# A change to a kernel

A Trainium2 kernel in raw Bass. Each change is traced through the code before it is run; then its result is given, and at the end why.

## The inputs

From the reference program:

~~~python
D_MODEL = 2048
BATCH = 1
SEQ = 256
DEPTH = 1
CHUNK = 64
N_META = 16
LEAD_PAD = CHUNK - N_META
Q_BLOCK = 128
MIX_WIDTH = D_MODEL
RET_WIDTH = MIX_WIDTH // 2
MLA_WIDTH = MIX_WIDTH - RET_WIDTH
RET_HEADS = 8
RET_HEAD_DIM = RET_WIDTH // RET_HEADS
MLA_HEADS = 8
MLA_V_DIM = MLA_WIDTH // MLA_HEADS
MLA_NOPE_DIM = 128
MLA_ROPE_DIM = 64
Q_LORA = 512
KV_LORA = 256
MLA_QK_DIM = MLA_NOPE_DIM + MLA_ROPE_DIM
D_FF = 4 * D_MODEL
ROPE_BASE = 10000.0
EPS = 1e-6
IN_SIZES = [RET_WIDTH, RET_WIDTH, RET_WIDTH, RET_WIDTH, Q_LORA, KV_LORA, MLA_ROPE_DIM]
IN_WIDTH = int(sum(IN_SIZES))
IN_SPLITS = [int(v) for v in np.cumsum(IN_SIZES)[:-1]]
kernel_name = "hymba_retention_mla_streaming_block"
_drawn_inputs = setup_inputs
def setup_inputs(seed: int = 0) -> dict:
    key = jax.random.key(seed)
    ks = jax.random.split(key, 16)
    f32 = jnp.float32
    def w(k, shape, fan_in):
        return jax.random.normal(k, shape, f32) * (fan_in ** -0.5)
    def gain(k, shape):
        return 1.0 + 0.02 * jax.random.normal(k, shape, f32)
    return {
        "x": jax.random.normal(ks[0], (BATCH, SEQ, D_MODEL), f32),
        "meta_tokens": jax.random.normal(ks[1], (N_META, D_MODEL), f32),
        "norm_mix_g": gain(ks[2], (DEPTH, D_MODEL)),
        "w_in": w(ks[3], (DEPTH, D_MODEL, IN_WIDTH), D_MODEL),
        "ret_out_g": gain(ks[4], (DEPTH, RET_WIDTH)),
        "q_norm_g": gain(ks[5], (DEPTH, Q_LORA)),
        "w_uq": w(ks[6], (DEPTH, Q_LORA, MLA_HEADS * MLA_QK_DIM), Q_LORA),
        "kv_norm_g": gain(ks[7], (DEPTH, KV_LORA)),
        "w_uk": w(ks[8], (DEPTH, KV_LORA, MLA_HEADS * MLA_NOPE_DIM), KV_LORA),
        "w_uv": w(ks[9], (DEPTH, KV_LORA, MLA_HEADS * MLA_V_DIM), KV_LORA),
        "mla_out_g": gain(ks[10], (DEPTH, MLA_WIDTH)),
        "w_o": w(ks[11], (DEPTH, MIX_WIDTH, D_MODEL), MIX_WIDTH),
        "norm_mlp_g": gain(ks[12], (DEPTH, D_MODEL)),
        "w_up": w(ks[13], (DEPTH, D_MODEL, D_FF), D_MODEL),
        "w_down": w(ks[14], (DEPTH, D_FF, D_MODEL), D_FF),
        "final_norm_g": gain(ks[15], (D_MODEL,)),
    }
def setup_inputs(seed=0):
    import zlib
    import numpy as np
    out = dict(_drawn_inputs(seed))
    spreads = {}
    factors = {'ret_out_g': 8.0,
     'q_norm_g': 4.841,
     'kv_norm_g': 3.386,
     'mla_out_g': 4.997,
     'norm_mlp_g': 3.66,
     'final_norm_g': 2.751}
    for name, (base, spread) in spreads.items():
        noise = np.random.default_rng([zlib.crc32(name.encode()), seed]).standard_normal(out[name].shape)
        drawn = base * np.exp(spread * noise) if base else spread * noise
        out[name] = __import__('jax').numpy.asarray(drawn.astype(out[name].dtype))
    for name, factor in factors.items():
        out[name] = (out[name] * factor).astype(out[name].dtype)
    return out
~~~

## The kernel

This version passes the check below. Parts that the changes do not touch are left out, as marked.

~~~python
from contextlib import ExitStack
import numpy as np
import concourse.bass as bass
from concourse import mybir
F32 = mybir.dt.float32
F32R = mybir.dt.float32r
ALU = mybir.AluOpType
ACT = mybir.ActivationFunctionType
AX = mybir.AxisListType
P = 128
D = 2048
FRAMES = 256
META = 16
TOK = META + FRAMES
CHUNK = 64
HEADS = 8
HD = 128
NOPE, ROPE = 128, 64
QL, KVL = 512, 256
DFF = 8192
EPS = 1e-6
KT = D // P
W = KT * P
RAWS = 4
PLAN = [("kv", 0), ("kv", 1), *(("cq", k) for k in range(QL // P)), ("kr", 0), ("V", 0)]
for h in range(HEADS):
    PLAN += [("M", h // 2)] * (h % 2 == 0) + [("gate", h - 1)] * (h > 0) + [("q", h), ("k", h), ("v", h)]
PLAN += [("gate", HEADS - 1)]
CHUNK_OF = {name: c for c, name in enumerate(PLAN)}
BLOCK_OF = {name: b for b, name in enumerate(n for n in PLAN if n[0] not in "VM")}
# ... lines 31 to 38 stand in the diff
GROUP = 512
GROUPS = D // GROUP
PER_CHUNK = W // GROUP
HALF_D = SEG // 2
C_SEG = SEG + 2 * HALF_D
# ... lines 44 to 54 left out
PAIR_CHUNKS = [C_MLP + s * C_SEG + SEG + d for s in range(SEGS) for d, (kind, _) in enumerate(down_mix(s)) if kind == "pair"]
PAIR_OF = {c: i for i, c in enumerate(PAIR_CHUNKS)}
# ... lines 57 to 62 stand in the diff
M_R, M_K = 2 * QL, 3 * QL
K_ID, K_CEN, K_ONE, K_DIST, K_MASK, K_LG, K_COSR, K_SINR, K_COSM, K_SINM, K_EPS, K_SEL, K_TAIL = (
    0, 128, 256, 384, 896, 1312, 1320, 1592, 1864, 2136, 2432, 2433, 2435)
K_END = 2437
G_MIX, G_Q, G_KV, G_RET, G_MLA, G_MLP, G_FIN = 0, 16, 20, 22, 30, 38, 54
G_END = 70
# ... lines 69 to 76 left out
mla_s_ps mla_s mla_max mla_exp mla_inv mla_p pt_ps pt_m pt_f mla_o_ps mla_o mla_sq mla_ss mla_ss_ps mla_sd
mla_rstd mla_a mla_hi mla_lo
# ... lines 79 to 85 stand in the diff
w_0a w_0b w_0c w_1a w_1c part_hi part_lo""".split()
def hymba_block(nc, w_in, w_o, w_up, w_down, x_all, x_frames, gains_in, consts_in, gfin_in, out):
    ctx = ExitStack()
    with ctx:
        sem = {n: ctx.enter_context(nc.semaphore(n)) for n in EVENTS}
# ... lines 91 to 95 left out
        def place(name, shape, dt=F32):
            t = nc.alloc_sbuf_tensor_at(name, [P] + shape, dt, offset=here[0])
            size = 4
            for n in shape:
                size *= n
            here[0] += (size + 31) // 32 * 32
            return t
        raw = [place(f"raw{i}", [W]) for i in range(RAWS)]
        hi = [place(f"hi{i}", [W], F32R) for i in range(2)]
        lo = [place(f"lo{i}", [W], F32R) for i in range(2)]
        xs_at = here[0]
        xs = place("xs", [KT, 2 * TOK], F32R)
        hid_at = here[0]
        hid = place("hid", [2 * HEADS, 2 * TOK], F32R)
# ... lines 110 to 118 left out
        gate = place("gate", [FRAMES])
# ... lines 120 to 123 left out
        res = place("res", [TILES, D])
        half_at = here[0]
        half_b = [place(f"half_b{i}", [FRAMES]) for i in range(2)]
        gains = place("gains", [G_END])
# ... lines 128 to 130 left out
        rstdx = place("rstdx", [TOK])
        sum_sq = place("sum_sq", [FRAMES])
# ... lines 133 to 138 stand in the diff
        ones_r = place("ones_r", [P], F32R)
        mu = place("mu", [3])
        assert here[0] <= nc.sbuf_usable_end
        here[0] = hid_at + 2 * KT * TOK * 4
        mla_o = place("mla_o", [HEADS, FRAMES])
# ... lines 144 to 149 left out
        probs = place("probs", [SCORES])
        assert here[0] <= rest_at
# ... lines 152 to 158 stand in the diff
        x_sq = place("x_sq", [KT, TOK])
        here[0] = hid_at + HEADS * 2 * TOK * 4
# ... lines 161 to 174 left out
        pt_m = place("pt_m", [P])
# ... lines 176 to 190 left out
        gfin = place("gfin", [D])
# ... lines 192 to 212 left out
        fin_sq = place("fin_sq", [GROUP])
        here[0] = rstdx_at
        fin_ss = place("fin_ss", [TILES, GROUPS])
        fin_pre = place("fin_pre", [TILES])
# ... lines 217 to 222 left out
        def bank(name):
# ... lines 224 to 230 stand in the diff
        center = consts[:, K_CEN:K_CEN + P]
        ones = consts[:, K_ONE:K_ONE + P]
# ... lines 233 to 238 left out
        eps = consts[:, K_EPS:K_EPS + 1]
# ... lines 240 to 245 left out
        def gain(col):
            return gains[:, bass.ds(col, 1)]
# ... lines 248 to 262 left out
        def _(sp):
            def load(src, c, more=0):
                if c >= RAWS:
                    before = c - (RAWS_MLP if c >= C_MLP + RAWS_MLP else RAWS)
                    sp.wait_ge(sem["lo_ready"], 2 * before + 2 + 2 * more)
                    if before in PAIR_OF:
                        sp.wait_ge(sem["t_4"], PAIR_OF[before] + 1)
                sp.dma_start(raw[raw_of(c)][:], src).then_inc(raw_landed[raw_of(c)], 16)
# ... lines 271 to 288 left out
            sp.dma_start(consts[:], consts_in).then_inc(sem["consts_landed"], 16)
            load(w_in[6], 6)
            load(w_in[7], 7)
# ... lines 292 to 305 stand in the diff
                    load(w_up[SEG * s + j], c0 + j)
                for d in range(2 * HALF_D):
                    load(w_down[2 * HALF_D * s + d], c0 + SEG + d)
                    if s == SEGS - 1 and d == HALF_D:
                        sp.wait_ge(sem["chunk_used"], 2 * (c0 + SEG))
                        sp.dma_start(gfin[:], gfin_in).then_inc(sem["gfin"], 16)
# ... lines 312 to 315 left out
            sp.dma_start(out[:, 1, 0:ACT_SCALED], res[:, 1, 0:ACT_SCALED]).then_inc(sem["stored"], 16)
            sp.wait_ge(sem["fin_dve"], 4)
            sp.dma_start(out[:, 1, ACT_SCALED:], res[:, 1, ACT_SCALED:]).then_inc(sem["stored"], 16)
            sp.wait_ge(sem["stored"], 48)
        @block.tensor
# ... lines 321 to 327 stand in the diff
                    if n % 8 == 0:
                        pe.wait_ge(sem["lo_ready"], 2 * c + n // 8 + 1 + 2 * more)
                    if n == 0 and first and b >= 2:
                        pe.wait_ge(sem["acc_read"], b - 1 + bmore)
                    if ready is not None:
                        ready(k)
                    wh = hi[c % 2][:, k * P:k * P + P]
                    wl = lo[c % 2][:, k * P:k * P + P]
                    end = last and n == KT - 1
                    if end:
                        mm(a[:, FRAMES:], wl, hi_of(k), False, False)
# ... lines 339 to 346 stand in the diff
                return xs[:, k, META:TOK]
            def inside(steps):
                return lambda k: steps[k]() if k in steps else None
# ... lines 350 to 356 left out
            def narrow(name, ready=None):
                c, b = CHUNK_OF[name], BLOCK_OF[name]
                for k in range(KT):
                    if k % 8 == 0:
                        pe.wait_ge(sem["lo_ready"], 2 * c + k // 8 + 1)
                    if k == 0:
                        pe.wait_ge(sem["acc_read"], b - 1)
                    if ready is not None:
                        ready(k)
                    m = narrow_step(c, k, b)
                    if k % 8 == 7:
                        m.then_inc(sem["chunk_used"], 1)
# ... lines 369 to 376 left out
                        m.then_inc(sem["chunk_used"], 1)
                for c in range(2):
                    pe.wait_ge(sem["lo_ready"], 2 * c + 2)
# ... lines 380 to 384 left out
                            m.then_inc(sem["chunk_used"], 1)
                    m.then_inc(sem["chunk_used"], 1)
# ... lines 387 to 395 left out
                pe.wait_ge(sem["lo_ready"], 2 * c + 1)
# ... lines 397 to 403 left out
                m.then_inc(sem["chunk_used"], 1)
                pe.wait_ge(sem["lo_ready"], 2 * c + 2)
# ... lines 406 to 419 left out
                pe.wait_ge(sem["lo_ready"], 2 * c + 2)
# ... lines 421 to 444 left out
                                m.then_inc(sem["chunk_used"], 1)
# ... lines 446 to 453 left out
                pe.wait_ge(sem["mla_o"], h)
# ... lines 455 to 474 left out
                pe.wait_ge(sem["pt_m"], 2 * h + 2)
# ... lines 476 to 480 left out
                   True).then_inc(sem["mla_o_ps"], 1)
# ... lines 482 to 485 left out
                pe.wait_ge(sem["acc_read"], BLOCK_OF["v", g] + 1)
                pe.wait_ge(sem["qn_lo"], p + 1)
                if g:
                    pe.wait_ge(sem["ret_sd"], g)
# ... lines 490 to 504 left out
                   True).then_inc(sem["ret_o_ps"], 1)
            def ret_var(g):
                pe.wait_ge(sem["ones_r"], 1)
                pe.wait_ge(sem["ret_sq_hi"], g + 1)
                pe.wait_ge(sem["ret_sq_lo"], g + 1)
                mm(ps_y[:, 0:FRAMES], ones_r[:], sq_lo[:], True, False)
                mm(ps_y[:, 0:FRAMES], ones_r[:], sq_hi[:], False, True).then_inc(sem["var_ps"], 1)
# ... lines 512 to 528 left out
                mm(ps_kn[:, 0:FRAMES], ones, sum_sq[:]).then_inc(sem["mla_ss_ps"], 1)
            for h in range(HEADS):
# ... lines 531 to 546 left out
                if early:
                    mla_values(h)
                else:
# ... lines 550 to 589 stand in the diff
                elif s == SEGS - 1 and n % 2 == 0:
# ... lines 591 to 593 left out
                else:
                    assert t == 0
# ... lines 596 to 607 stand in the diff
                def mixed_act(n):
# ... lines 609 to 611 left out
                pe.wait_ge(sem["lo_ready"], 2 * c + 1)
# ... lines 613 to 620 left out
                pe.wait_ge(sem["lo_ready"], 2 * c + 2)
# ... lines 622 to 625 left out
                    pe.wait_ge(sem["acc_read"], B_MLP + SEG * (s + 1))
# ... lines 627 to 629 left out
            def quad_chunk(s, c, q, banks, firsts, lasts):
                for j in range(PER_CHUNK):
                    if j % 2 == 0:
                        pe.wait_ge(sem["lo_ready"], 2 * c + j // 2 + 1)
# ... lines 634 to 636 left out
                    if j % 2 == 1:
                        m.then_inc(sem["chunk_used"], 1)
            for s in range(SEGS):
                c0, b0 = C_MLP + s * C_SEG, B_MLP + s * SEG
                def m_parts(k):
                    pe.wait_ge(sem["m_lo"], k + 1)
# ... lines 643 to 656 stand in the diff
                    kind, n = mixes[d]
# ... lines 658 to 678 left out
                            pe.wait_ge(sem["lo_ready"], 2 * c + j // 2 + 1)
# ... lines 680 to 683 left out
        def _(act):
            def copy(o, i):
                return act.activation(o, i, ACT.Copy)
            def split_hi(c, part, more=0):
                if c >= C_END:
                    return
                if part == 0:
                    act.wait_ge(raw_landed[raw_of(c)], 16 * landings(c) + 4 * more)
                act.wait_ge(sem["chunk_used"], 2 * (c - 2) + part + 1 + 2 * more)
                if c in PAIR_OF and part == 1:
                    act.wait_ge(sem["t_2"], PAIR_OF[c] + 1)
                copy(halves(hi, c, part), raw_half(c, part)).then_inc(sem["hi_ready"], 1)
                if c in PAIR_OF and part == 1:
                    act.wait_ge(sem["t_4"], PAIR_OF[c] + 1)
                    act.wait_ge(sem["t_used"], PAIR_OF[c])
                    copy(t_hi[:], t_raw[:]).then_inc(sem["t_hi"], 1)
            def b_copy(c, w, more=0):
                act.wait_ge(sem["chunk_used"], 2 * c + 2 + 2 * more)
                return copy(half_b[w % 2][:], acc_of[0][:, FRAMES:]).then_inc(sem["half_b"], 1)
            acc_of = [None]
            def wide_block(c, b, w, more=0, ahead=True):
                acc_of[0] = acc[b % 2]
                if ahead:
                    split_hi(c + 2, 0, more)
                b_copy(c, w, more)
                if ahead:
                    split_hi(c + 2, 1, more)
            act.dma_start(gains[:], gains_in).then_inc(sem["gains_landed"], 16)
            act.dma_start(x_in[:, 0:2, :], x_all[:, 0:2, :]).then_inc(x_part[0], 16)
            act.wait_ge(sem["meta_pad"], 1)
# ... lines 714 to 721 left out
                                   scale=gain(G_MIX + k)).then_inc(sem["x_hi"], 1)
# ... lines 723 to 746 left out
            act.wait_ge(sem["acc_read"], 2)
# ... lines 748 to 751 left out
                act.wait_ge(sem["acc_read"], BLOCK_OF["cq", k] + 1)
# ... lines 753 to 773 left out
                act.wait_ge(sem["chunk_used"], 2 * c + 2)
                copy(plain[:], a[:, 0:TOK])
                copy(swapped_[0:64, :], a[64:128, 0:TOK])
                copy(swapped_[64:128, :], a[0:64, 0:TOK]).then_inc(sem["acc_read"], 1)
# ... lines 778 to 804 left out
                act.wait_ge(sem["chunk_used"], 2 * c + 2)
# ... lines 806 to 812 left out
                act.wait_ge(sem["acc_read"], BLOCK_OF["q", h] + 1)
# ... lines 814 to 824 left out
            def mla_turned(h):
                act.wait_ge(sem["pt_ps"], h + 1)
                for n in range(2):
                    act.activation(pt_m[0:2 * META, n * CHUNK:(n + 1) * CHUNK], ps_v[0:2 * META, CHUNK:P], ACT.Identity,
                                   scale=consts[0:2 * META, K_TAIL + n:K_TAIL + n + 1]).then_inc(sem["pt_m"], 1)
            def mla_square(h):
                act.wait_ge(sem["mla_o"], h + 1)
                act.activation(t2[:], mla_o[:, h, :], ACT.Square).then_inc(sem["mla_sq"], 1)
            def ret_decay(g):
                if g:
                    act.wait_ge(sem["ret_s"], 2 * g)
# ... lines 836 to 841 stand in the diff
            def ret_root(g):
                act.wait_ge(sem["var_ps"], g + 1)
                act.activation(z[:], ps_y[:, 0:FRAMES], ACT.Sqrt, bias=eps, scale=1.0 / HD).then_inc(sem["ret_sd"], 1)
            def ret_round(g):
                act.wait_ge(sem["ret_a"], g + 1)
                copy(hid[:, g, META:TOK], cen[:]).then_inc(sem["ret_hi"], 1)
            def gate_exp(g):
                act.wait_ge(sem["gate_z"], g + 1)
                act.activation(gate[:], gate_z[:], ACT.Exp, scale=-1.0).then_inc(sem["gate_exp"], 1)
            for h in range(HEADS):
# ... lines 852 to 873 left out
                if early:
                    mla_square(h)
                    split_hi(CHUNK_OF["v", h] + 2, 0)
# ... lines 877 to 887 stand in the diff
            acc_of[0] = acc[BLOCK_OF[LAST] % 2]
            def mla_round(k):
# ... lines 890 to 922 stand in the diff
            def read_out(s, g, names):
                for name in names:
                    copy(kept_of(g, name), prod[name][:]).then_inc(sem["p_read"], 1)
            def square(g, t):
# ... lines 927 to 931 left out
                    act.wait_ge(sem["fin_ss"], TILES * g + t)
                act.activation(fin_sq[:], res[:, t, g * GROUP:(g + 1) * GROUP], ACT.Square,
                               accum_out=fin_ss[:, t, g:g + 1]).then_inc(sem["fin_ss"], 1)
            for s in range(SEGS):
                c0, b0, w0 = C_MLP + s * C_SEG, B_MLP + s * SEG, W_MLP + s * SEG
                for j in range(SEG):
                    n = SEG * s + j
                    pair = (j - PLAIN) // 2
                    acc_of[0] = acc[(b0 + j) % 2]
# ... lines 941 to 951 stand in the diff
                        act.activation(sq[:], r[:], ACT.Square).then_inc(sem["up_sq"], 1)
                        act.activation(act_p[:, slot, 0:FRAMES], r[:], ACT.Square).then_inc(sem["up_hi"], 1)
                    elif s == SEGS - 1:
                        if pair == 0:
                            act.wait_ge(sem["merged"], 2 * STEPS * s)
                        act.activation(t2[:], r[:], ACT.Square).then_inc(sem["up_sq"], 1)
                        act.activation(act_x[:, pair, 0:FRAMES], r[:], ACT.Square).then_inc(sem["up_hi"], 1)
# ... lines 959 to 966 stand in the diff
                    split_hi(c + 2, 0)
                    if d == 0:
                        sums_hi(PAIRS * s + PAIRS - 1)
                    if kind == "second" and n == QUADS - 1:
                        act.wait_ge(sem["chunk_used"], 2 * c + 2)
# ... lines 972 to 976 left out
                        act.wait_ge(sem["chunk_used"], 2 * c + 2)
# ... lines 978 to 992 left out
                act.wait_ge(sem["fin_ss"], TILES * (GROUPS - 1) + t + 1)
                act.wait_ge(sem["fin_pre"], 3)
# ... lines 995 to 1000 left out
        def _(dve):
            def tt(o, a, b, op):
                return dve.tensor_tensor(o, a, b, op)
            def split_lo(c, part, more=0):
                if c >= C_END:
                    return
                p = PAIR_OF.get(c)
                if p is not None:
                    u = raw[raw_of(c)][:].rearrange("p (j f) -> p j f", j=PER_CHUNK)
                    t_of = t_raw[:].rearrange("p (j f) -> p j f", j=3)
                if p is not None and part == 0:
                    dve.wait_ge(raw_landed[raw_of(c)], 16 * landings(c))
                    if p:
                        dve.wait_ge(sem["t_lo"], p)
                    tt(t_of[:, 0:2, :], u[:, 1:3, :], u[:, 2:4, :], ALU.subtract).then_inc(sem["t_31"], 1)
                    dve.wait_ge(sem["t_31"], p + 1)
                    tt(u[:, 2, :], u[:, 1, :], t_of[:, 1, :], ALU.subtract).then_inc(sem["t_2"], 1)
                if p is not None and part == 1:
                    dve.wait_ge(sem["t_2"], p + 1)
                    tt(t_of[:, 2, :], u[:, 0, :], u[:, 2, :], ALU.subtract).then_inc(sem["t_4"], 1)
                dve.wait_ge(sem["hi_ready"], 2 * c + part + 1 + 2 * more)
                tt(halves(lo, c, part), raw_half(c, part), halves(hi, c, part).bitcast(F32),
                   ALU.subtract).then_inc(sem["lo_ready"], 1)
                if p is not None and part == 1:
                    dve.wait_ge(sem["t_hi"], p + 1)
                    tt(t_lo[:], t_raw[:], t_hi[:].bitcast(F32), ALU.subtract).then_inc(sem["t_lo"], 1)
            def sum_ab(o, b, w, wmore=0):
                dve.wait_ge(sem["half_b"], w + 1 + wmore)
                return tt(o, acc[b % 2][:, 0:FRAMES], half_b[w % 2][:], ALU.add)
            def x_rest(k):
                dve.wait_ge(sem["x_hi"], k + 1)
# ... lines 1032 to 1045 left out
                dve.wait_ge(sem["chunk_used"], 2 * c + 2)
                dve.tensor_copy(ckv[:, c, :], acc[c % 2][:, 0:TOK]).then_inc(sem["acc_read"], 1)
# ... lines 1048 to 1124 left out
            dve.wait_ge(sem["acc_read"], BLOCK_OF["kr", 0] + 1)
# ... lines 1126 to 1153 left out
                    dve.wait_ge(sem["chunk_used"], 2 * CHUNK_OF["V", 0] + 2)
# ... lines 1155 to 1195 left out
                dve.wait_ge(sem["acc_read"], BLOCK_OF["k", h] + 1)
# ... lines 1197 to 1204 left out
                dve.wait_ge(sem["chunk_used"], 2 * c + 2)
                tt(rv[:], acc[b % 2][:, 0:TOK], rstdx[:], ALU.mult).then_inc(sem["acc_read"], 1)
# ... lines 1207 to 1233 left out
                dve.wait_ge(sem["mla_o_ps"], h + 1)
                dve.tensor_copy(mla_o[:, h, :], ps_qn[:, 0:FRAMES]).then_inc(sem["mla_o"], 1)
# ... lines 1236 to 1260 left out
            def ret_norm(g):
                dve.wait_ge(sem["gate_exp"], g + 1)
                dve.wait_ge(sem["ret_sd"], g + 1)
                dve.scalar_tensor_tensor(out=gate[:], in0=gate[:], scalar=1.0, in1=z[:], op0=ALU.add,
                                         op1=ALU.mult).then_inc(sem["gate_den"], 1)
                dve.wait_ge(sem["gate_den"], g + 1)
                dve.reciprocal(r[:], gate[:]).then_inc(sem["ret_inv"], 1)
                dve.wait_ge(sem["ret_inv"], g + 1)
                dve.wait_ge(sem["gate"], g + 1)
                dve.scalar_tensor_tensor(out=cen[:], in0=cen[:], scalar=gain(G_RET + g), in1=r[:], op0=ALU.mult,
                                         op1=ALU.mult).then_inc(sem["ret_a"], 1)
            def ret_rest(g):
                dve.wait_ge(sem["ret_hi"], g + 1)
                tt(hid[:, g, TOK + META:], cen[:], hid[:, g, META:TOK].bitcast(F32), ALU.subtract).then_inc(sem["ret_lo"], 1)
# ... lines 1275 to 1277 left out
                sum_ab(gate_z[:], BLOCK_OF["gate", g], HALF_OF["gate", g]).then_inc(sem["acc_read"], 1)
# ... lines 1279 to 1310 left out
            def mla_scale(k):
                tt(mla_o[:, k, :], mla_o[:, k, :], rstd[:], ALU.mult).then_inc(sem["mla_a"], 1)
            def mla_rest(k):
                dve.wait_ge(sem["mla_hi"], k + 1)
                dve.scalar_tensor_tensor(out=hid[:, HEADS + k, TOK + META:], in0=mla_o[:, k, :], scalar=gain(G_MLA + k),
                                         in1=hid[:, HEADS + k, META:TOK].bitcast(F32), op0=ALU.mult,
# ... lines 1317 to 1358 stand in the diff
                   act_w[:, n % PAIRS, 0, P:].bitcast(F32), ALU.subtract).then_inc(sem["s_lo"], 1)
            def mixed_acts(n):
                a0, a1, b0_, b1 = t2[:, 0:P], t2[:, P:], sq[:, 0:P], sq[:, P:]
                tt(sums[:, 0, :], a1, b1, ALU.add).then_inc(sem["s_sum"], 1)
                tt(sums[:, 2, :], a0, a1, ALU.subtract).then_inc(sem["s_sum"], 1)
# ... lines 1364 to 1399 left out
            def group_gain(g):
                dve.wait_ge(sem["gfin"], 16)
                dve.wait_ge(sem["fin_ss"], TILES * (g + 1))
                for t in range(TILES):
                    part = res[:, t, g * GROUP:(g + 1) * GROUP]
                    tt(part, part, gfin[:, g * GROUP:(g + 1) * GROUP], ALU.mult).then_inc(sem["fin_g"], 1)
            merges = 0
            for s in range(SEGS):
                c0, b0, w0 = C_MLP + s * C_SEG, B_MLP + s * SEG, W_MLP + s * SEG
                for j in range(SEG):
                    n = SEG * s + j
                    pair = (j - PLAIN) // 2
# ... lines 1412 to 1417 stand in the diff
                    if j > PLAIN and j % 2 == 0:
                        sums_lo(PAIRS * s + pair - 1)
                    dve.wait_ge(sem["acc_read"], b0 + j + 1)
# ... lines 1421 to 1435 left out
                    if s and j < PLAIN:
                        for _ in range((2, 2, 1, 2, 2, 1, 2, 2)[j]):
                            merge(merges)
# ... lines 1439 to 1445 stand in the diff
                    if d == 0:
                        sums_lo(PAIRS * s + PAIRS - 1)
                    split_lo(c + 2, 1)
                    if kind == "second" and n == QUADS - 1:
                        dve.wait_ge(sem["chunk_used"], 2 * c + 2)
# ... lines 1451 to 1458 left out
                            dve.wait_ge(sem["chunk_used"], 2 * c + 2)
# ... lines 1460 to 1465 left out
                dve.tensor_reduce(fin_pre[:, t:t + 1], fin_ss[:, t, 0:GROUPS - 1], AX.X, ALU.add).then_inc(sem["fin_pre"], 1)
            dve.wait_ge(sem["fin_pre"], 2)
            dve.tensor_scalar(fin_pre[:], fin_pre[:], 1.0 / D, EPS, ALU.mult, ALU.add).then_inc(sem["fin_pre"], 1)
# ... lines 1469 to 1482 left out
        def _(pool):
            def tt(o, a, b, op):
                return pool.tensor_tensor(o, a, b, op)
            pool.memset(sum_sq[:], 0.0).then_inc(sem["meta_pad"], 1)
            def q_cos(h):
                pool.wait_ge(sem["acc_read"], BLOCK_OF["q", h] + 1)
                tt(rq[:], zq[:], cos_r[:, META:], ALU.mult).then_inc(sem["rq_cos"], 1)
            def k_cos(h):
                pool.wait_ge(sem["acc_read"], BLOCK_OF["k", h] + 1)
# ... lines 1492 to 1504 left out
            for h in range(HEADS):
# ... lines 1506 to 1510 left out
                k_cos(h)
# ... lines 1512 to 1529 stand in the diff
    c[:, K_ID:K_ID + P] = np.eye(P)
    c[:, K_CEN:K_CEN + P] = np.eye(P) - 1.0 / P
# ... lines 1532 to 1563 left out
def blocks(w):
    k, n = w.shape
    return w.reshape(k // P, P, n // P, P).transpose(2, 1, 0, 3).reshape(n // P, P, k)
# ... lines 1567 to 1571 left out
def kernel(x, meta_tokens, norm_mix_g, w_in, ret_out_g, q_norm_g, w_uq, kv_norm_g, w_uk, w_uv, mla_out_g, w_o,
# ... lines 1573 to 1602 left out
    frames = rows(a(x)[0].T)
    tokens = np.concatenate([rows(a(meta_tokens).T), frames], 2)
# ... lines 1605 to 1613 stand in the diff
    aps = {n: nc.dram_tensor(n, v.shape, mybir.dt.from_np(v.dtype), kind="ExternalInput").ap() for n, v in ins.items()}
    aps["out"] = nc.dram_tensor("out", (P, TILES, D), F32, kind="ExternalOutput").ap()
# ... lines 1616 to 1618 left out
~~~

## The check

Each version is built for the chip and then run in the instruction-level simulator with its race detector on. The run must end, and the outputs must be finite and agree with the reference within bounds. A version can fail by a data race, a semaphore race, a deadlock, NaN or inf, wrong values, a read of memory that it has not written, or a refusal by the build. The simulator fills memory that was never written with NaN and refuses most reads of bytes that still belong to an earlier tile. The race detector takes semaphore waits and drains, with what follows from them, as order. Queue order serves between TensorE's matmuls and transposes, except in the row-tile case below; on another engine it does not order a compute instruction's write after an earlier compute instruction's read, whatever the distance. It also counts as data races, when nothing orders them, two engines on one PSUM bank and 32-partition quadrant, reads included; two matmuls from different row tiles of one tiling mode into one bank and quadrant; and two Pool instructions in which different Q7 cores both read or both write the same 16 partitions, the cores being counted from each operand's start partition. A wait on an engine's compute instruction covers its earlier compute instructions. Most reads of SBUF or PSUM bytes last written under another tensor's name are refused, padding included.

## Change 1, to the kernel above

~~~diff
--- before.py
+++ after.py
@@ -31,8 +31,8 @@
 HALF_OF = {name: w for w, name in enumerate(n for n in PLAN if n[0] in ("cq", "q", "gate"))}
 LAST = ("gate", HEADS - 1)
 C_GATE7 = CHUNK_OF[LAST]
-C_WO, B_WO, W_WO = len(PLAN), len(BLOCK_OF), len(HALF_OF)
-C_MLP, B_MLP, W_MLP = C_WO + KT, B_WO + KT, W_WO + KT
+C_WO = len(PLAN)
+C_MLP, B_MLP, W_MLP = C_WO + KT, len(BLOCK_OF), len(HALF_OF)
 SEGS = 4
 SEG = DFF // P // SEGS
 TILES = FRAMES // P
@@ -57,6 +57,8 @@
 READ_ORDER = ("p2", "p6", "p1", "p7", "p5", "p4", "p3")
 STEPS = 7
 WO_ORDER = [*range(HEADS - 1), *range(HEADS, 2 * HEADS), HEADS - 1]
+WO_ALL = KT // 2
+WO_PARTS = (KT - WO_ALL) // PER_CHUNK
 PIECES = ((0, 0, 2), (0, 2, 4), (1, 0, 4), (0, 4, 8), (1, 4, 8))
 X_PARTS = ((0, 2), (2, 4), (4, 8), (8, 12), (12, 16))
 ACT_SCALED = 1024
@@ -79,7 +81,7 @@
 rq_sw rq_cos rq_sin rq_ready rk_cos rk_sin rk_ready decay ret_s_ps ret_y_ps ret_s ret_v
 ret_o_ps cen ret_mu ones_r ret_sq ret_sq_hi ret_sq_lo var_ps ret_sd ret_inv ret_a ret_hi ret_lo
 gate_z gate_exp gate_den gate
-x_back wo_res ht_ps ht gfin m_hi m_lo h_sq h_ss h_ss_ps h_sd h_rstd
+x_back wo_ps h_sum ht_ps ht gfin m_hi m_lo h_sq h_ss h_ss_ps h_sd h_rstd
 up_r up_sq up_hi up_lo s_sum s_hi s_lo t_31 t_2 t_4 t_hi t_lo t_used p_read p8_read merged
 dn_ps dn_h fin_ss fin_g fin_pre fin_sd fin_rstd fin_act fin_dve stored
 gains_landed consts_landed table_in
@@ -133,6 +135,7 @@
         rstd = place("rstd", [FRAMES])
         sq_at = here[0]
         sq = place("sq", [FRAMES])
+        diag = sq
         z = place("z", [FRAMES])
         r = place("r", [FRAMES])
         t2 = place("t2", [FRAMES])
@@ -152,7 +155,6 @@
         here[0] = hid_at + (2 * KT * TOK + HEADS * FRAMES) * 4
         decay = place("decay", [D_END])
         ret_v = place("ret_v", [3 * P])
-        h_res = place("h_res", [KT, FRAMES])
         assert here[0] <= rest_at
         here[0] = hid_at
         x_in = place("x_in", [KT, TOK])
@@ -224,7 +226,7 @@
             return ctx.enter_context(nc.psum_tensor(name, [P, 512], F32))
         acc = [bank(f"acc{i}") for i in range(2)]
         ps_qn, ps_qr, ps_kn, ps_v, ps_x, ps_y = (bank(n) for n in ("ps_qn", "ps_qr", "ps_kn", "ps_v", "ps_x", "ps_y"))
-        turned = (ps_qn, ps_qr)
+        wo_acc = ((ps_qn, ps_kn), (ps_v, acc[(BLOCK_OF[LAST] + 1) % 2]), (ps_qr, acc[BLOCK_OF[LAST] % 2]), (ps_x, ps_y))
         prod = {"p1": ps_qr, "p2": ps_kn, "p3": ps_v, "p4": acc[1], "p5": ps_x, "p6": ps_qn, "p7": acc[0], "p8": ps_y}
         tail_acc = {2: (ps_kn, ps_qn), 3: (ps_qr, ps_x)}
         ident = consts[:, K_ID:K_ID + P]
@@ -292,14 +294,12 @@
             with sp.Fori(1, C_WO // 4 - 1) as i:
                 for j in range(4):
                     load(w_in[4 * i + 4 + j], 4 + j, 4 * i)
-            for j in range(4):
+            for j in range(KT):
                 load(w_o[j], C_WO + j)
-            sp.wait_ge(sem["mla_o_ps"], HEADS)
-            sp.wait_ge(sem["ret_o_ps"], HEADS)
-            sp.dma_start(h_res[:], x_frames).then_inc(sem["x_back"], 16)
-            with sp.Fori(1, KT // 4) as i:
-                for j in range(4):
-                    load(w_o[4 * i + j], C_WO + j, 4 * i)
+                if j == 3:
+                    for done in ("mla_o_ps", "ret_o_ps", "gate_exp", "gate"):
+                        sp.wait_ge(sem[done], HEADS)
+                    sp.dma_start(res[:], x_frames).then_inc(sem["x_back"], 16)
             for s in range(SEGS):
                 c0 = C_MLP + s * C_SEG
                 for j in range(SEG):
@@ -321,7 +321,7 @@
         def _(pe):
             def mm(o, l, m, start=True, stop=True):
                 return pe.matmul(o, l, m, start=start, stop=stop)
-            def wide(c, b, wide_of, hi_of, more=0, bmore=0, first=True, last=True, span=(0, KT), ready=None, late=False):
+            def wide(c, b, wide_of, hi_of, more=0, bmore=0, first=True, last=True, span=(0, KT), ready=None):
                 a = acc[b % 2]
                 for n in range(*span):
                     k = n
@@ -339,8 +339,8 @@
                     m = mm(a[:].rearrange("p (a t) -> p a t", a=2), wh, wide_of(k), first and n == 0, end)
                     if not end:
                         m = mm(a[:, FRAMES:], wl, hi_of(k), False, False)
-                    if n % 8 == 7 and not (late and n == 7):
-                        m.then_inc(sem["chunk_used"], 2 if late else 1)
+                    if n % 8 == 7:
+                        m.then_inc(sem["chunk_used"], 1)
             def x_wide(k):
                 return xs[:, k, :].rearrange("p (a t) -> p a t", a=2)[:, :, META:]
             def x_hi(k):
@@ -550,40 +550,70 @@
                     mla_turn(h)
                 if h:
                     ret_var(h - 1)
-                narrow(("v", h), ready=inside({10: mla_total}) if early else None)
+                narrow(("v", h), ready=inside({12: mla_total}) if early else None)
                 if not early:
                     mla_values(h)
             frames(LAST, ready=inside({
                 3: lambda: ret_scores(HEADS - 1), 13: lambda: ret_values(HEADS - 1)}))
-            def hid_wide(k):
-                return hid[:, k, :].rearrange("p (a t) -> p a t", a=2)[:, :, META:]
-            def hid_hi(k):
-                return hid[:, k, META:TOK]
-            def wo_block(j, **more):
-                wide(C_WO + j, B_WO + j, lambda k: hid_wide(WO_ORDER[k]), lambda k: hid_hi(WO_ORDER[k]), **more)
-            def mixed(k, j):
+            def product(o, x, w, first, last):
+                mm(o[:], x[0], w[0], first, False)
+                mm(o[:], x[0], w[1], False, False)
+                return mm(o[:], x[1], w[0], False, last)
+            def unit(c, j):
+                return hi[c % 2][:, j * GROUP:(j + 1) * GROUP], lo[c % 2][:, j * GROUP:(j + 1) * GROUP]
+            def wo_ready(k):
                 tile = WO_ORDER[k]
-                if tile == 3 and j == 1:
-                    ret_var(HEADS - 1)
                 if tile < HEADS:
                     pe.wait_ge(sem["ret_lo"], tile + 1)
                 else:
                     pe.wait_ge(sem["mla_lo"], tile - HEADS + 1)
-            for span in ((0, HEADS - 1), (HEADS - 1, KT - 1), (KT - 1, KT)):
-                for j in range(2):
-                    wo_block(j, span=span, ready=lambda k, j=j: mixed(k, j), late=j == 1)
-            def turn(j):
-                pe.wait_ge(sem["acc_read"], B_WO + j + 1)
-                if j % 4 == 0 and j:
-                    pe.wait_ge(sem["ht"], TILES * (j // 4))
-                for t in range(TILES):
-                    m = pe.transpose(turned[t][:, j % 4 * P:j % 4 * P + P], h_res[:, j, t * P:t * P + P], ident)
-                if j % 4 == 3:
+            def wo_act(k, t):
+                tile = WO_ORDER[k]
+                return (hid[:, tile, META + t * P:META + t * P + P], hid[:, tile, TOK + META + t * P:TOK + META + t * P + P])
+            def wo_turn(g):
+                pe.wait_ge(sem["ht"], TILES * (g + 1))
+                for j in range(PER_CHUNK):
+                    for t in range(TILES):
+                        m = pe.transpose(wo_acc[g][j // 2][:, j % 2 * FRAMES + t * P:j % 2 * FRAMES + t * P + P],
+                                         res[:, t, g * GROUP + j * P:g * GROUP + j * P + P], ident)
                     m.then_inc(sem["ht_ps"], 1)
-            turn(0)
-            for j in range(2, KT):
-                wo_block(j)
-                turn(j - 1)
+            pe.wait_ge(sem["mla_o"], HEADS)
+            pe.wait_ge(sem["mla_sd"], 1)
+            pe.wait_ge(sem["pt_m"], 2 * HEADS)
+            for k in range(WO_ALL):
+                c = C_WO + k
+                wo_ready(k)
+                for g in range(GROUPS):
+                    if g % 2 == 0:
+                        pe.wait_ge(sem["lo_ready"], 2 * c + g // 2 + 1)
+                    for t in range(TILES):
+                        if k == 0 and g == 1 and t == 0:
+                            ret_var(HEADS - 1)
+                            pe.wait_ge(sem["acc_read"], BLOCK_OF[LAST])
+                        if k == 0 and g == 2 and t == 0:
+                            pe.wait_ge(sem["acc_read"], BLOCK_OF[LAST] + 1)
+                        if k == 0 and g == 3 and t == 1:
+                            pe.wait_ge(sem["ret_sd"], HEADS)
+                        m = product(wo_acc[g][t], wo_act(k, t), unit(c, g), k == 0, False)
+                    if g % 2 == 1:
+                        m.then_inc(sem["chunk_used"], 1)
+            for g in range(GROUPS):
+                for n in range(WO_PARTS):
+                    c = C_WO + WO_ALL + WO_PARTS * g + n
+                    k0 = WO_ALL + PER_CHUNK * n
+                    pe.wait_ge(sem["lo_ready"], 2 * c + 2)
+                    for t in range(TILES):
+                        for j in range(PER_CHUNK):
+                            wo_ready(k0 + j)
+                            m = product(wo_acc[g][t], wo_act(k0 + j, t), unit(c, j), False,
+                                        n == WO_PARTS - 1 and j == PER_CHUNK - 1)
+                            if t == TILES - 1 and j == 1:
+                                m.then_inc(sem["chunk_used"], 1)
+                        if n == WO_PARTS - 1 and t == 0:
+                            m.then_inc(sem["wo_ps"], 1)
+                    m.then_inc(sem["chunk_used"], 1)
+                    if n == 0 and g:
+                        wo_turn(g - 1)
             def act_of(s, n, t):
                 if n < PLAIN:
                     tile = act_p[:, n, :]
@@ -596,12 +626,6 @@
                     i = (n - PLAIN) // 2
                     return act_w[:, i, 0, 0:P], act_w[:, i, 1, 0:P]
                 return tile[:, t * P:t * P + P], tile[:, FRAMES + t * P:FRAMES + t * P + P]
-            def product(o, x, w, first, last):
-                mm(o[:], x[0], w[0], first, False)
-                mm(o[:], x[0], w[1], False, False)
-                return mm(o[:], x[1], w[0], False, last)
-            def unit(c, j):
-                return hi[c % 2][:, j * GROUP:(j + 1) * GROUP], lo[c % 2][:, j * GROUP:(j + 1) * GROUP]
             def pair_chunk(s, g, i, c):
                 mix, first, last = 2 * s + g, i == 0, i == PAIRS - 1
                 p, a, b = PAIR_OF[c], PLAIN + 2 * i, PLAIN + 2 * i + 1
@@ -643,14 +667,17 @@
                 if s:
                     pe.wait_ge(sem["p_read"], STEPS * 2 * s - 1)
                 for j in range(SEG):
-                    wide(c0 + j, b0 + j, x_wide, x_hi, ready=m_parts if s == 0 and j == 0 else None)
                     if s == 0 and j == 0:
-                        turn(KT - 1)
-                        pe.wait_ge(sem["h_ss"], KT)
-                        mm(ps_x[:, 0:FRAMES], ones, sum_sq[:]).then_inc(sem["h_ss_ps"], 1)
+                        pe.wait_ge(sem["m_lo"], KT - PER_CHUNK)
+                        wide(c0, b0, x_wide, x_hi, last=False, span=(0, 6))
+                        wo_turn(GROUPS - 1)
+                        wide(c0, b0, x_wide, x_hi, first=False, span=(6, KT), ready=m_parts)
+                        pe.wait_ge(sem["h_ss"], TILES)
+                        mm(ps_qn[:, 0:FRAMES], ones, diag[:]).then_inc(sem["h_ss_ps"], 1)
+                    else:
+                        wide(c0 + j, b0 + j, x_wide, x_hi)
                 cd = c0 + SEG
                 if s == 0:
-                    pe.wait_ge(sem["ht"], TILES * KT // 4)
                     pe.wait_ge(sem["h_sd"], 1)
                 mixes = down_mix(s)
                 for d in range(2 * HALF_D if s < SEGS - 1 else HALF_D):
@@ -836,6 +863,8 @@
                 act.activation(decay[:], dist, ACT.Exp, scale=consts[:, K_LG + g:K_LG + g + 1]).then_inc(sem["decay"], 1)
             def ret_out(g):
                 act.wait_ge(sem["ret_o_ps"], g + 1)
+                if g:
+                    act.wait_ge(sem["ret_lo"], g)
                 copy(cen[:], ps_qr[:, 0:FRAMES]).then_inc(sem["cen"], 1)
                 act.activation(sq[:], ps_qr[:, 0:FRAMES], ACT.Square).then_inc(sem["ret_sq"], 1)
                 act.activation(sq_hi[:], ps_qr[:, 0:FRAMES], ACT.Square).then_inc(sem["ret_sq_hi"], 1)
@@ -877,11 +906,12 @@
                     act.wait_ge(sem["mla_ss_ps"], 1)
                     act.activation(rstd[:], ps_kn[:, 0:FRAMES], ACT.Sqrt, bias=eps,
                                    scale=1.0 / (HEADS * HD)).then_inc(sem["mla_sd"], 1)
+                    ret_round(h - 1)
                     split_hi(CHUNK_OF["v", h] + 2, 1)
                 else:
                     v_block(h)
-                if h:
-                    ret_round(h - 1)
+                    if h:
+                        ret_round(h - 1)
                 if not early:
                     mla_square(h)
             g = HEADS - 1
@@ -890,33 +920,40 @@
                 act.wait_ge(sem["mla_a"], k + 1)
                 act.activation(hid[:, HEADS + k, META:TOK], mla_o[:, k, :], ACT.Identity,
                                scale=gain(G_MLA + k)).then_inc(sem["mla_hi"], 1)
-            for k in range(3):
-                mla_round(k)
             split_hi(C_GATE7 + 2, 0)
-            mla_round(3)
-            mla_round(4)
             ret_out(g)
             b_copy(C_GATE7, HALF_OF[LAST])
-            for k in range(5, HEADS):
-                mla_round(k)
             split_hi(C_GATE7 + 2, 1)
+            ret_root(g)
             gate_exp(g)
-            ret_root(g)
-            ret_round(g)
-            def wo_block(j, j0, more=0):
-                wide_block(C_WO + j0, B_WO + j0, W_WO + j0, more)
-                act.wait_ge(sem["acc_read"], B_WO + j0 + 1 + more)
-                act.activation(sq[:], h_res[:, j, :], ACT.Square).then_inc(sem["h_sq"], 1)
-                act.activation(xs[:, j, META:TOK], h_res[:, j, :], ACT.Identity,
-                               scale=gain(G_MLP + j)).then_inc(sem["m_hi"], 1)
-            def turned_read(n):
-                act.wait_ge(sem["ht_ps"], n + 1)
+            def h_square(g):
                 for t in range(TILES):
-                    copy(res[:, t, n * GROUP:(n + 1) * GROUP], turned[t][:]).then_inc(sem["ht"], 1)
-            for j in range(KT):
-                wo_block(j, j)
-                if j % 4 == 0 and j:
-                    turned_read(j // 4 - 1)
+                    act.wait_ge(sem["ht"], TILES * g + t + 1)
+                    if g or t:
+                        act.wait_ge(sem["h_sq"], TILES * g + t)
+                    act.activation(fin_sq[:], res[:, t, g * GROUP:(g + 1) * GROUP], ACT.Square,
+                                   accum_out=fin_ss[:, t, g:g + 1]).then_inc(sem["h_sq"], 1)
+            def m_round(g):
+                for j in range(PER_CHUNK):
+                    n = PER_CHUNK * g + j
+                    act.wait_ge(sem["ht_ps"], n + 1)
+                    act.activation(xs[:, n, META:TOK], wo_acc[g][j // 2][:, j % 2 * FRAMES:(j % 2 + 1) * FRAMES],
+                                   ACT.Identity, scale=gain(G_MLP + n)).then_inc(sem["m_hi"], 1)
+            for k in range(KT):
+                split_hi(C_WO + k + 2, 0)
+                split_hi(C_WO + k + 2, 1)
+                if k == 1:
+                    ret_round(g)
+                if 1 <= k <= 4:
+                    for n in range(2):
+                        mla_round(2 * k - 2 + n)
+                n, part = divmod(k - WO_ALL, WO_PARTS)
+                if n >= 1 and part == 0:
+                    h_square(n - 1)
+                if n >= 1 and part == 1:
+                    m_round(n - 1)
+            m_round(GROUPS - 1)
+            h_square(GROUPS - 1)
             def sums_hi(n):
                 act.wait_ge(sem["s_sum"], 4 * n + 4)
                 copy(act_w[:, n % PAIRS, 0, P:], sums[:].rearrange("p n t -> p (n t)")).then_inc(sem["s_hi"], 1)
@@ -941,11 +978,13 @@
                     split_hi(c0 + j + 2, 0)
                     if j > PLAIN and j % 2 == 0:
                         sums_hi(PAIRS * s + pair - 1)
+                    if s == 0 and j == 0:
+                        act.wait_ge(sem["h_sq"], TILES * GROUPS)
                     b_copy(c0 + j, w0 + j)
                     split_hi(c0 + j + 2, 1)
                     if s == 0 and j == 0:
                         act.wait_ge(sem["h_ss_ps"], 1)
-                        act.activation(rstd[:], ps_x[:, 0:FRAMES], ACT.Sqrt, bias=eps, scale=1.0 / D).then_inc(sem["h_sd"], 1)
+                        act.activation(rstd[:], ps_qn[:, 0:FRAMES], ACT.Sqrt, bias=eps, scale=1.0 / D).then_inc(sem["h_sd"], 1)
                     act.wait_ge(sem["up_r"], n + 1)
                     if j < PLAIN or j % 2:
                         slot = j if j < PLAIN else PLAIN + pair
@@ -959,8 +998,6 @@
                     else:
                         act.activation(t2[:], r[:], ACT.Square).then_inc(sem["up_sq"], 1)
                         act.activation(act_w[:, pair, 0, 0:P], r[:, 0:P], ACT.Square).then_inc(sem["up_hi"], 1)
-                    if s == 0 and j == 0:
-                        turned_read(GROUPS - 1)
                 cd = c0 + SEG
                 for d, (kind, n) in enumerate(down_mix(s)):
                     c, g = cd + d, d // HALF_D
@@ -1317,42 +1354,57 @@
                                          op1=ALU.subtract).then_inc(sem["mla_lo"], 1)
             g = HEADS - 1
             c = CHUNK_OF["v", g]
-            split_lo(c + 2, 0)
             ret_norm(g - 1)
             dve.wait_ge(sem["mla_sd"], 1)
             dve.reciprocal(rstd[:], rstd[:]).then_inc(sem["mla_rstd"], 1)
             dve.wait_ge(sem["chunk_used"], 2 * c + 2)
             tt(rv[:], acc[BLOCK_OF["v", g] % 2][:, 0:TOK], rstdx[:], ALU.mult).then_inc(sem["acc_read"], 1)
-            dve.wait_ge(sem["mla_rstd"], 1)
-            for k in range(3):
-                mla_scale(k)
+            ret_rest(g - 1)
+            split_lo(c + 2, 0)
             ret_in(g)
             split_lo(c + 2, 1)
-            ret_rest(g - 1)
-            for k in range(3, HEADS):
-                mla_scale(k)
             split_lo(C_GATE7 + 2, 0)
             sum_ab(gate_z[:], BLOCK_OF[LAST], HALF_OF[LAST]).then_inc(sem["acc_read"], 1)
             ret_sq_rest(g)
-            for k in range(HEADS):
-                mla_rest(k)
             split_lo(C_GATE7 + 2, 1)
-            ret_norm(g)
-            ret_rest(g)
-            def residual(n, b, res_ready):
-                dve.wait_ge(res_ready[0], res_ready[1])
-                tt(h_res[:, n, :], acc[b % 2][:, 0:FRAMES], t2[:], ALU.add).then_inc(sem["acc_read"], 1)
-            def wo_block(j, j0, m=0):
-                split_lo(C_WO + j0 + 2, 0, m)
-                residual(j, B_WO + j0, (sem["wo_res"], j + 1))
-                split_lo(C_WO + j0 + 2, 1, m)
-                dve.wait_ge(sem["m_hi"], j + 1)
-                dve.scalar_tensor_tensor(out=xs[:, j, TOK + META:], in0=h_res[:, j, :], scalar=gain(G_MLP + j),
-                                         in1=xs[:, j, META:TOK].bitcast(F32), op0=ALU.mult,
-                                         op1=ALU.subtract).then_inc(sem["m_lo"], 1)
-            with dve.Fori(0, KT // 4) as i:
-                for j in range(4):
-                    wo_block(4 * i + j, j, 4 * i)
+            dve.wait_ge(sem["mla_rstd"], 1)
+            def h_add(g):
+                for t in range(TILES):
+                    if t == 0:
+                        dve.wait_ge(sem["wo_ps"], g + 1)
+                    else:
+                        dve.wait_ge(sem["chunk_used"], 2 * (C_WO + WO_ALL + WO_PARTS * (g + 1)))
+                    part = res[:, t, g * GROUP:(g + 1) * GROUP]
+                    tt(part, wo_acc[g][t][:], part, ALU.add).then_inc(sem["ht"], 1)
+            def m_rest(g):
+                for j in range(PER_CHUNK):
+                    n = PER_CHUNK * g + j
+                    dve.wait_ge(sem["m_hi"], n + 1)
+                    dve.scalar_tensor_tensor(out=xs[:, n, TOK + META:], scalar=gain(G_MLP + n),
+                                             in0=wo_acc[g][j // 2][:, j % 2 * FRAMES:(j % 2 + 1) * FRAMES],
+                                             in1=xs[:, n, META:TOK].bitcast(F32), op0=ALU.mult,
+                                             op1=ALU.subtract).then_inc(sem["m_lo"], 1)
+            for k in range(KT):
+                split_lo(C_WO + k + 2, 0)
+                if k == 0:
+                    for n in range(HEADS):
+                        mla_scale(n)
+                if k == 1:
+                    ret_norm(g)
+                split_lo(C_WO + k + 2, 1)
+                if k == 2:
+                    ret_rest(g)
+                if 2 <= k <= 5:
+                    for n in range(2):
+                        mla_rest(2 * k - 4 + n)
+                n, part = divmod(k - WO_ALL, WO_PARTS)
+                if n >= 1 and part == 1:
+                    m_rest(n - 1)
+                if n >= 0 and part == 1:
+                    if n == 0:
+                        dve.wait_ge(sem["x_back"], 16)
+                    h_add(n)
+            m_rest(GROUPS - 1)
             def sums_lo(n):
                 dve.wait_ge(sem["s_hi"], n + 1)
                 tt(act_w[:, n % PAIRS, 1, P:], sums[:].rearrange("p n t -> p (n t)"),
@@ -1412,6 +1464,12 @@
                     split_lo(c0 + j + 2, 0)
                     sum_ab(z[:], b0 + j, w0 + j).then_inc(sem["acc_read"], 1)
                     if s == 0 and j == 0:
+                        dve.wait_ge(sem["h_sq"], TILES * GROUPS)
+                        dve.tensor_reduce(fin_pre[:], fin_ss[:], AX.X, ALU.add).then_inc(sem["h_sum"], 1)
+                        dve.wait_ge(sem["h_sum"], 1)
+                        for t in range(TILES):
+                            dve.tensor_scalar(diag[:, t * P:t * P + P], ident, fin_pre[:, t:t + 1], None,
+                                              ALU.mult).then_inc(sem["h_ss"], 1)
                         dve.wait_ge(sem["h_sd"], 1)
                         dve.reciprocal(rstd[:], rstd[:]).then_inc(sem["h_rstd"], 1)
                         dve.wait_ge(sem["h_rstd"], 1)
@@ -1439,7 +1497,7 @@
                             merges += 1
                 cd = c0 + SEG
                 if s == 0:
-                    dve.wait_ge(sem["ht"], TILES * KT // 4)
+                    dve.wait_ge(sem["ht"], TILES * GROUPS)
                 for d, (kind, n) in enumerate(down_mix(s)):
                     c, g = cd + d, d // HALF_D
                     split_lo(c + 2, 0)
@@ -1512,18 +1570,6 @@
                 mla_sum(h)
             gate_norm(HEADS - 1)
             gate_mul(HEADS - 1)
-            def res_sum(n, w, wm, done):
-                pool.wait_ge(sem["half_b"], w + 1 + wm)
-                tt(t2[:], half_b[w % 2][:], h_res[:, n, :], ALU.add).then_inc(done, 1)
-            pool.wait_ge(sem["mla_ss_ps"], 1)
-            pool.memset(sum_sq[:], 0.0).then_inc(sem["meta_pad"], 1)
-            pool.wait_ge(sem["meta_pad"], 2)
-            pool.wait_ge(sem["x_back"], 16)
-            with pool.Fori(0, KT // 4) as i:
-                for j in range(4):
-                    res_sum(4 * i + j, W_WO + j, 4 * i, sem["wo_res"])
-                    pool.wait_ge(sem["h_sq"], 4 * i + j + 1)
-                    tt(sum_sq[:], sum_sq[:], sq[:], ALU.add).then_inc(sem["h_ss"], 1)
 def constants():
     f = np.float32
     c = np.zeros((P, K_END), f)
@@ -1605,9 +1651,11 @@
     g = [a(norm_mix_g)[0], a(q_norm_g)[0], a(kv_norm_g)[0], a(ret_out_g)[0], a(mla_out_g)[0], a(norm_mlp_g)[0],
          a(final_norm_g)]
     gains = np.concatenate([v.reshape(-1, P).T for v in g], 1)
-    out_proj = blocks(a(w_o)[0].reshape(KT, P, D)[WO_ORDER].reshape(D, D))
+    wo = a(w_o)[0].reshape(KT, P, GROUPS, GROUP)[WO_ORDER]
+    late = wo[WO_ALL:].reshape(WO_PARTS, PER_CHUNK, P, GROUPS, GROUP).transpose(3, 0, 2, 1, 4)
+    out_proj = np.concatenate([wo[:WO_ALL].reshape(WO_ALL, P, W), late.reshape(KT - WO_ALL, P, W)])
     ins = {"w_in": stream_in, "w_o": out_proj, "w_up": up, "w_down": down,
-           "x_all": tokens, "x_frames": frames, "gains_in": gains, "consts_in": constants(),
+           "x_all": tokens, "x_frames": a(x)[0].reshape(TILES, P, D).transpose(1, 0, 2), "gains_in": gains, "consts_in": constants(),
            "gfin_in": np.broadcast_to(a(final_norm_g)[None], (P, D))}
     ins = {n: np.ascontiguousarray(v) for n, v in ins.items()}
     nc = bacc.Bacc("TRN2", target_bir_lowering=False, num_devices=1)
~~~

### Trace

1. The hunks, in order.
- Constants: `B_WO`, `W_WO` go; `B_MLP = len(BLOCK_OF)`, `W_MLP = len(HALF_OF)`; `WO_ALL` = 8, `WO_PARTS` = 2 (`PER_CHUNK` = 4).
- Semaphores: `wo_res` becomes `wo_ps`, `h_sum`.
- SBUF: `diag = sq`; `h_res` goes.
- PSUM: `wo_acc` spans all eight banks.
- SP: `w_o` loads unrolled; `x_frames` lands in `res` after four waits.
- PE: `late` goes; `mla_total` moves to step 12; the projection is rebuilt on `product`, with `wo_turn`; the first MLP block is split; `h_ss_ps` uses `ps_qn`, `diag`.
- ACT: `ret_out` waits `ret_lo`; `ret_round` moves; `ret_root` precedes `gate_exp`; `h_square`, `m_round` are new.
- DVE: tail reordered; `h_add`, `m_rest`, the `diag` build are new.
- Pool: residual loop removed.
- Host: `out_proj`, `x_frames` relaid.

2. Counts. PLAN holds 8 + 4 + 7 + 24 + 1 = 44 chunks, so `C_WO` = 44, `C_MLP` = 60. Blocks are 44 − 5 = 39, so `BLOCK_OF[LAST]` = 38, `B_MLP` = 39. `wo_acc[1][1]` = `acc[1]`, `wo_acc[2][1]` = `acc[0]`. Each new chunk raises `chunk_used` twice, as `split_hi` expects. `late` orders chunks as (g, n), matching `WO_PARTS * g + n`; the row `k0 + j` matches unit j.

3. First writes into the eight banks, at k = 0. `ps_qn`: `mla_o` ≥ 8 covers the DVE copy. `ps_kn`: `mla_sd` ≥ 1. `ps_v`: `pt_m` ≥ 16; the line that raises `pt_f` is left out. `acc[1]`: `acc_read` ≥ 38 is the v7 read. `acc[0]`: ≥ 39 is `sum_ab`, which waits on `b_copy`. `ps_qr`: `ret_var(7)` waits `ret_sq_hi` 8, the last read in `ret_out`. `ps_y`: `ret_sd` ≥ 8. `ps_x`: `ret_values(7)` should follow its last read, but those lines are left out. Each product with `first` owns a whole bank, so no group clears another's written-bits.

4. Deadlock at the tail? ACT `ret_root(7)` needs PE at k = 0, g = 1, which needs `lo_ready` 89, `ret_sq_hi` 8, `ret_sq_lo` 8 and `ret_lo` 1. Chunk 44 part 0 is split in the v7 block (42 + 2); `ret_sq_rest` precedes `split_lo(45, 1)`. g = 2 needs `lo_ready` 90 and `acc_read` 39, both earlier on DVE. `split_hi(46, 0)` needs `chunk_used` 89, raised after g = 1. ACT `ret_round(7)` at k = 1 needs DVE `ret_norm(7)` at k = 1, which follows `split_lo(47, 0)`; ACT has issued that half already. PE k = 7 needs `mla_lo` 1, from DVE k = 2, after ACT `mla_round(0)` at k = 1. No cycle forms.

5. Late phase. `h_add(0)` at DVE k = 9 follows `split_lo(55, 1)`, needing `chunk_used` 108, the end of chunk 53; t = 1 waits 2·(52 + 2) = 108. `wo_turn(0)` follows chunk 54 and waits `ht` 2. ACT `m_round(0)` at k = 11 follows `split_hi(57, 1)`, needing 112, the end of chunk 55, after the turn. At the last group, PE waits `m_lo` 12 (DVE k = 15, before `h_add(3)`), runs six steps, then `wo_turn(3)` waits `ht` 8. ACT k = 15 needs `chunk_used` 120. The chain ends.

6. Reuse of `acc[1]` and `acc[0]` by the MLP. Block 39 writes `acc[1]` after `m_lo` 12, which covers `m_rest(1)` and, through `m_hi`, `m_round(1)`. Block 40 writes `acc[0]` after `m_lo` 16. `ps_qn` is rewritten after the same waits. These close.

7. Two engines on one bank inside `m_round` and `m_rest`. The bank is `wo_acc[g][j // 2]`, so j = 0 and j = 1 share one bank, columns 0:256 and 256:512, all 128 partitions; j = 2 and 3 share the other.

ACT against PE: `m_round` j = 0 waits `ht_ps` ≥ 4g + 1, raised by the transposes of j = 0. The transposes of j = 1 write the same bank and raise 4g + 2. For g = 0, `m_round(0)` follows `split_hi(57, 1)`, whose wait `chunk_used` ≥ 112 is on a matmul issued after the whole `wo_turn(0)`. That wait covers the transposes; g = 1, 2 close alike at k = 13, 15. For g = 3, `m_round(3)` follows k = 15, whose largest wait is 120, raised before `wo_turn(3)`. ACT n = 12 waits only `ht_ps` ≥ 13 and reads `ps_x[:, 0:256]`, while the j = 1 transposes write `ps_x[:, 256:512]`. Nothing orders that read against those writes.

DVE against ACT: `m_rest(0)` runs at DVE k = 11 after `split_lo(57, 1)`, which waits `hi_ready` 116, an ACT instruction issued before `m_round(0)`. DVE j = 0 waits `m_hi` ≥ 1 and reads `ps_qn[:, 0:256]`. ACT j = 1 reads `ps_qn[:, 256:512]` after `ht_ps` ≥ 2 and waits on no `m_lo`. DVE j = 0 does not wait `m_hi` ≥ 2. The two reads are unordered. The Trainium skill, PSUM — Partial Sum Buffer, states that any two engines on one bank and quadrant collide, read against read included and at disjoint columns too, and the check counts exactly this as a data race. The missing order is the same on every schedule. It repeats for j = 2, 3 on `ps_kn` and for every group.

8. `h_add` against PE. t = 0 waits `wo_ps`, and PE then writes only the t = 1 bank; t = 1 waits the chunk's end. The transposes wait `ht`. `h_square` reads `res` after `ht`. Ordered.

9. `res` load. The waits on `gate_exp` and `gate` suggest that `res` shares bytes with earlier buffers; those placements are left out. `h_add` waits `x_back` before its first read, and the DMA writes under the name `res`.

10. `fin_ss`, `fin_pre`, `fin_sq`. `fin_ss` sits at `rstdx_at`; the last printed `rstdx` read raises `acc_read` 38, which PE waits on before anything that leads to `ht`. All eight entries are written before the reduce, behind `h_sq` 8. The place of `fin_sq` is left out; the new ACT wait on `h_sq` before `b_copy` hints at an overlap with `half_b`. No finding rests on it.

11. `diag`. DVE writes both halves of `sq` after `ret_sq_rest(7)` on its own queue; later waits such as `ret_hi` 8 chain through `ret_sq_lo`, `var_ps` and `ret_sd`. The ACT rewrite of `sq` follows `h_ss_ps`. `ones` times `diag` gives each column its token's sum of squares, which is the wanted value.

12. Removed Pool block. `meta_pad` 2 and `wo_res` have no printed waiter left; `h_ss` now reaches 2 and PE waits `TILES`. `ht` reaches 8, as DVE expects. `rstd` is read by `mla_scale` after `mla_rstd`.

13. Weighing. No printed operand is illegal, and no deadlock appears before the late phase. The first certain fault is the unordered pair on `ps_qn` at group 0: ACT's `m_round` j = 1 against DVE's `m_rest` j = 0. The PE write against the ACT read on `ps_x` at group 3 would come later. The version should fail with a PSUM bank conflict reported as a data race.

Verdict before the run: it fails with a data race (chance of passing: 5 in 100).

### Result

The version failed with a data race.

~~~text
PsumBankConflict: PSUM bank conflict (core 0): DVE READ(ps_qn) and the earlier Activation READ(ps_qn) both use PSUM bank 2, partitions 0-31, and nothing orders them: the earlier instruction is Activation instruction #362 and engine DVE is only synchronized with Activation instructions through #361.
Prior Instruction I-8049 : ACT Activation wait:S[ht_ps]>=2 out=[dt.float32r@xs_57_set+560:[[8704, 128], [1, 256]]] in=[dt.float32@ps_qn_set+256:[[512, 128], [1, 256]], 0, dt.float32@gains_71_set+39:[[70, 128], [1, 1]], 0] func=ActivationFunctionType.Identity  update:S[m_hi]++1
Current Instruction I-10245 : DVE TensorScalarPtr wait:S[m_hi]>=1 out=[dt.float32r@xs_57_set+288:[[8704, 128], [1, 256]]] in=[dt.float32@ps_qn_set:[[512, 128], [1, 256]], dt.float32@gains_71_set+38:[[70, 128], [1, 1]], dt.float32@xs_57_set+16:[[8704, 128], [1, 256]]] op0=AluOpType.mult reverse0=False op1=AluOpType.subtract reverse1=False apply_transpose=False is_tensor_scalar_addr=False is_scalar_tensor_tensor=True is_tensor_tensor_scan=False negate_second_output=False  update:S[m_lo]++1
~~~

## Trying a fix

Step 7 found this fault: Activation #362 reads `ps_qn` columns 256:512 after `ht_ps` 2, and DVE, known only through #361 by `m_hi` 1, reads columns 0:256. Whole-group counts must be awaited: `m_hi` in `m_rest`, and `ht_ps` in `m_round` for step 7's group 3 overlap.

~~~diff
--- before.py
+++ after.py
@@ -937,5 +937,5 @@
                 for j in range(PER_CHUNK):
                     n = PER_CHUNK * g + j
-                    act.wait_ge(sem["ht_ps"], n + 1)
+                    act.wait_ge(sem["ht_ps"], PER_CHUNK * (g + 1))
                     act.activation(xs[:, n, META:TOK], wo_acc[g][j // 2][:, j % 2 * FRAMES:(j % 2 + 1) * FRAMES],
                                    ACT.Identity, scale=gain(G_MLP + n)).then_inc(sem["m_hi"], 1)
@@ -1380,5 +1380,5 @@
                 for j in range(PER_CHUNK):
                     n = PER_CHUNK * g + j
-                    dve.wait_ge(sem["m_hi"], n + 1)
+                    dve.wait_ge(sem["m_hi"], PER_CHUNK * (g + 1))
                     dve.scalar_tensor_tensor(out=xs[:, n, TOK + META:], scalar=gain(G_MLP + n),
                                              in0=wo_acc[g][j // 2][:, j % 2 * FRAMES:(j % 2 + 1) * FRAMES],
~~~

Group g then goes through its two banks in turn: PE transposes, ACT reads, DVE reads. The counts 4, 8, 12 and 16 are all reached: `wo_turn(3)` needs only `m_lo` 12 and `ht` 8, so no cycle forms. The remaining risk is a later fault the stop hid, such as the place of `fin_sq` or the reuse of `sq` as `diag`; the traced orders there hold, so passing is likely. Chance of passing: 85 in 100.

The patched version passed the check.

The run confirms both waits together, not each alone, and nothing ran on a chip. The patch cures the fault but over-orders: ACT's j = 2, 3 reads no longer overlap DVE's on the other bank. So "Whole-group counts must be awaited" is false: counts that cover both halves of one bank (4g + 2 for j = 0, 1 and 4g + 4 for j = 2, 3, on both semaphores) would give the missing order. "needs only `m_lo` 12 and `ht` 8" omits `lo_ready` 121 and `acc_read` 38. The forecast on `fin_sq` rests on a left-out placement.

## Why change 1 failed

The rule comes from the check and from the Trainium skill, PSUM — Partial Sum Buffer: two engines collide on one bank and quadrant, read against read and at disjoint columns too. Before the change DVE took this operand from `h_res` in SBUF, and ACT's bank reads waited for four column blocks of transposes. On a chip, overlapping reads raise `PSUM_COLLISION` and mostly return wrong data (trn2, not run for this kernel).

The trace in hindsight. Step 7 decided it and named the failing pair. Its second fault, ACT n = 12 against the j = 1 transposes into `ps_x`, was not reached by the failing run; in the patched version that wait becomes 16. Steps 3 (`pt_f`, `ps_x`), 9 (`res` placement) and 10 (`fin_sq` placement, a guessed overlap with `half_b`) rested on left-out lines. The patched version changes only the two waits and passes, so the check raises none of these doubts; the guessed overlap itself stays unconfirmed.

To carry over. When a change packs two results into halves of one PSUM bank and pipelines engines over them with a per-item count, check that any two accesses by different engines to one bank and quadrant are ordered one way or the other, reads included, whichever columns they touch.
